# A change to a kernel

A Trainium2 kernel in raw Bass. Each change is traced through the code before it is run; then its result is given, and at the end why.

## The inputs

From the reference program:

~~~python
D_MODEL = 1024
BATCH = 1
SEQ = 512
DEPTH = 2
MEM_LEN = 256
HEAD_DIM = 64
N_SB_HEADS = 12
N_MEM_HEADS = 4
DIL_GROUPS = ((128, 1), (512, 4), (2048, 16))
HEADS_PER_GROUP = 4
N_DIL_HEADS = HEADS_PER_GROUP * len(DIL_GROUPS)
SB_WIDTH = N_SB_HEADS * HEAD_DIM
MEM_WIDTH = N_MEM_HEADS * HEAD_DIM
DIL_WIDTH = N_DIL_HEADS * HEAD_DIM
D_FF = 2816
CONV_WIDTH = 3
Q_BLOCK = 128
N_A_LAYERS = DEPTH // 2
N_B_LAYERS = DEPTH - N_A_LAYERS
EPS = 1e-6
ALIBI_MAX_BIAS = 8.0
kernel_name = "yoco_stickbreaking_dilated_hybrid"
_drawn_inputs = setup_inputs
def setup_inputs(seed: int = 0) -> dict:
    key = jax.random.key(seed)
    ks = jax.random.split(key, 24)
    def w(k, shape, fan_in):
        return jax.random.normal(k, shape, jnp.float32) * fan_in ** -0.5
    def gain(k, shape):
        return 1.0 + 0.02 * jax.random.normal(k, shape, jnp.float32)
    na, nb = N_A_LAYERS, N_B_LAYERS
    return {
        'x': jax.random.normal(ks[0], (BATCH, SEQ, D_MODEL), jnp.float32),
        'mem': jax.random.normal(ks[1], (BATCH, MEM_LEN, D_MODEL), jnp.float32),
        'a_norm_attn': gain(ks[2], (na, D_MODEL)),
        'a_w_in': w(ks[3], (na, D_MODEL, 3 * SB_WIDTH + MEM_WIDTH), D_MODEL),
        'a_w_out': w(ks[4], (na, SB_WIDTH + MEM_WIDTH, D_MODEL), SB_WIDTH + MEM_WIDTH),
        'a_norm_mem': gain(ks[5], (na, D_MODEL)),
        'a_w_mem_kv': w(ks[6], (na, D_MODEL, 2 * MEM_WIDTH), D_MODEL),
        'a_norm_ffn': gain(ks[7], (na, D_MODEL)),
        'a_ffn_up': w(ks[8], (na, D_MODEL, 2 * D_FF), D_MODEL),
        'a_ffn_conv': w(ks[9], (na, CONV_WIDTH, 2 * D_FF), CONV_WIDTH),
        'a_ffn_down': w(ks[10], (na, D_FF, D_MODEL), D_FF),
        'kv_norm': gain(ks[11], (D_MODEL,)),
        'w_kv_shared': w(ks[12], (D_MODEL, 2 * DIL_WIDTH), D_MODEL),
        'b_norm_attn': gain(ks[13], (nb, D_MODEL)),
        'b_w_in': w(ks[14], (nb, D_MODEL, DIL_WIDTH + MEM_WIDTH), D_MODEL),
        'b_w_out': w(ks[15], (nb, DIL_WIDTH + MEM_WIDTH, D_MODEL), DIL_WIDTH + MEM_WIDTH),
        'b_norm_mem': gain(ks[16], (nb, D_MODEL)),
        'b_w_mem_kv': w(ks[17], (nb, D_MODEL, 2 * MEM_WIDTH), D_MODEL),
        'b_norm_ffn': gain(ks[18], (nb, D_MODEL)),
        'b_ffn_up': w(ks[19], (nb, D_MODEL, 2 * D_FF), D_MODEL),
        'b_ffn_conv': w(ks[20], (nb, CONV_WIDTH, 2 * D_FF), CONV_WIDTH),
        'b_ffn_down': w(ks[21], (nb, D_FF, D_MODEL), D_FF),
        'final_norm': gain(ks[22], (D_MODEL,)),
    }
def setup_inputs(seed=0):
    import zlib
    import numpy as np
    out = dict(_drawn_inputs(seed))
    spreads = {}
    factors = {'a_norm_attn': 3.927,
     'a_norm_mem': 8.0,
     'a_norm_ffn': 3.849,
     'kv_norm': 8.0,
     'b_norm_attn': 8.0,
     'b_norm_mem': 8.0,
     'b_norm_ffn': 4.824,
     'final_norm': 2.828}
    for name, (base, spread) in spreads.items():
        noise = np.random.default_rng([zlib.crc32(name.encode()), seed]).standard_normal(out[name].shape)
        drawn = base * np.exp(spread * noise) if base else spread * noise
        out[name] = __import__('jax').numpy.asarray(drawn.astype(out[name].dtype))
    for name, factor in factors.items():
        out[name] = (out[name] * factor).astype(out[name].dtype)
    return out
~~~

## The kernel

This version passes the check below. Parts that the changes do not touch are left out, as marked.

~~~python
from contextlib import ExitStack
import numpy as np
import concourse.bass as bass
from concourse import mybir
F32 = mybir.dt.float32
F32R = mybir.dt.float32r
ALU = mybir.AluOpType
ACT = mybir.ActivationFunctionType
AX_X = mybir.AxisListType.X
P = 128
T = 512
D = 1024
KT = D // P
TT = T // P
M = 256
# ... lines 16 to 18 left out
FF = 2816
FT = FF // P
# ... lines 21 to 24 left out
RAW = 3
# ... lines 26 to 29 left out
N_QMA = 8
# ... lines 31 to 42 left out
C_ALL = 1664
C_R = 5 * P
CS_FROM = C_ID
G_A, G_MA, G_FA, G_KV, G_B, G_MB, G_FB = range(7)
# ... lines 47 to 65 left out
def build(nc, x, mem, a_norm_attn, a_w_in, a_w_out, a_norm_mem, a_w_mem_kv, a_norm_ffn, a_ffn_up, a_ffn_conv,
# ... lines 67 to 69 left out
    with ctx:
        def sb(name, shape, dt=F32):
            return ctx.enter_context(nc.sbuf_tensor(name, shape, dt))
        def sem(name):
            return ctx.enter_context(nc.semaphore(name))
        cs = sb("cs", [P, C_ALL - CS_FROM])
        cr = sb("cr", [P, C_R], F32R)
        hT = sb("hT", [P, KT, T])
        y_hi = sb("y_hi", [P, KT, T], F32R)
        y_lo = sb("y_lo", [P, KT, T], F32R)
# ... lines 80 to 85 left out
        gains = sb("gains", [P, 56])
        conv = sb("conv", [P, 6 * 44])
        rT = sb("rT", [P, T])
        ss = sb("ss", [P, T])
        sq = sb("sq", [P, 2, T])
        st = sb("st", [P, 208])
        banks = [ctx.enter_context(nc.psum_tensor(f"bank{i}", [P, T], F32)) for i in range(8)]
        mem_s = [banks[2], banks[3]]
        TR = banks[7]
        OB = banks[6]
        ZB = (banks[2], banks[3], banks[4], banks[5], banks[7])
        vv_gap = ar[:, 12288:15360].rearrange("p (n x d) -> p n x d", n=4 * TT, x=3)[:, :, 1, :]
        cst_nat = hT[:, 6:8, :].rearrange("p k t -> p (k t)")[:, 0:C_R]
        ident = cs[:, C_ID - CS_FROM:C_ID - CS_FROM + P]
        nones = cs[:, C_NONE - CS_FROM:C_NONE - CS_FROM + P]
        nst_r, ntri_r, mask_r, ident_r, nones_r = (cr[:, c:c + P] for c in (C_NST, C_NTRI, C_MASK, C_ID, C_NONE))
        def gain(norm, k):
            return gains[:, norm * 8 + k:norm * 8 + k + 1]
        oT_hi = ar[:, 0:4096].rearrange("p (k t) -> p k t", k=KT)
        oT_lo = ar[:, 4096:8192].rearrange("p (k t) -> p k t", k=KT)
        ym = ar[:, 0:8192].rearrange("p (l s k t) -> p l s k t", l=2, s=2, k=KT)
# ... lines 107 to 119 left out
        act_hi = ar[:, 0:11264].rearrange("p (k t) -> p k t", k=FT)
        act_lo = ar[:, 11264:22528].rearrange("p (k t) -> p k t", k=FT)
        wx_hi = ar[:, 0:4096].rearrange("p (i d) -> p i d", i=DX)
        wx_lo = ar[:, 4096:8192].rearrange("p (i d) -> p i d", i=DX)
        km = [t[:, 0:1024].rearrange("p (s f t) -> p s f t", s=2, f=2) for t in (am, bm)]
# ... lines 125 to 131 stand in the diff
        ze = af[:, 1024:2048].rearrange("p (b t) -> p b t", b=2)
        spf = af[:, 2048:3072].rearrange("p (b t) -> p b t", b=2)
        wf = af[:, 3072:4096].rearrange("p (b t) -> p b t", b=2)
        pm = af[:, 2048:3072]
        gv = ss[:, 3 * P:4 * P]
        cw_nat = rT
        cw2_nat = ss
        scB = af[:, 0:3840]
        biasB = af[:, 3840:4096]
        qkfs = [qkf, sq[:, 0, :]]
        vTs = [vT, sq[:, 1, :]]
        qms, pmTs = [qm, qmB], [pmT, pmTB]
        own0 = st[:, 24:40].rearrange("p (x h i) -> p x h i", x=2, h=2)
        nmax = st[:, 40:64].rearrange("p (g h r) -> p g h r", g=3, h=2)
        den = st[:, 64:88].rearrange("p (g h r) -> p g h r", g=3, h=2)
        coef = st[:, 88:112].rearrange("p (g h r) -> p g h r", g=3, h=2)
        nmin = st[:, 112:120].rearrange("p (h r) -> p h r", h=2)
        total = st[:, 120:128].rearrange("p (h r) -> p h r", h=2)
        coef0x = st[:, 128:160].rearrange("p (i h r) -> p i h r", i=4, h=2)
        coef0 = st[:, 160:168].rearrange("p (i h) -> p i h", i=4)
        smax = st[:, 168:172]
        ub = af[:, 0:1024].rearrange("p (b t) -> p b t", b=2)
        cb = af[:, 1024:2048].rearrange("p (b t) -> p b t", b=2)
        sg = af[:, 2048:2560]
        prod = af[:, 2560:3072]
        sqn = sq[:, 0, :]
# ... lines 158 to 164 stand in the diff
        evicted = sem("evicted")
        cr_ready, tab_tr, tab_ready = sem("cr_ready"), sem("tab_tr"), sem("tab_ready")
        m_sq, m_var, m_exp, m_norm, m_tr, ym_hi, ym_lo = (sem(n) for n in ("m_sq", "m_var", "m_exp", "m_norm", "m_tr", "ym_hi", "ym_lo"))
        x_tr, h_ready, yhi, ylo, sq_done, ss_add = (sem(n) for n in ("x_tr", "h_ready", "yhi", "ylo", "sq_done", "ss_add"))
        ss_done, r_guess, r_ready = sem("ss_done"), sem("r_guess"), sem("r_ready")
        act_self, dve_self = sem("act_self"), sem("dve_self")
        kq_f, kq_hi, kq_lo = sem("kq_f"), sem("kq_hi"), sem("kq_lo")
        km_hi = sem("km_hi")
        vt_ready, vt_tr, v_hi, v_lo = sem("vt_ready"), sem("vt_tr"), sem("v_hi"), sem("v_lo")
        vv_zero = sem("vv_zero")
        ms_done, mmx, mexp, mpn, mt_done, mpt_hi, mpt_lo, mav, mo_hi, mo_ev = (sem(n) for n in (
            "ms_done", "mmx", "mexp", "mpn", "mt_done", "mpt_hi", "mpt_lo", "mav", "mo_hi", "mo_ev"))
        z_done, ln_done, sp_max, sp_acc, sp_hi, sp_lo, cum_done, w_exp, wt_hi, wt_lo, av_done, o_hi, o_ev = (sem(n) for n in (
            "z_done", "ln_done", "sp_max", "sp_acc", "sp_hi", "sp_lo", "cum_done", "w_exp", "wt_hi", "wt_lo", "av_done",
            "o_hi", "o_ev"))
        f_done = sem("f_done")
        tap_done, conv_half, conv_done, silu_done, prod_done, act_hi_done, act_lo_done, down_done = (sem(n) for n in (
            "tap_done", "conv_half", "conv_done", "silu_done", "prod_done", "act_hi_done", "act_lo_done", "down_done"))
        sc_done, bmax, bexp, co_gather, co_diff, co_exp, co_spread, co_back, scaled, bt_done, pt_hi, pt_lo, bav = (
            sem(n) for n in ("sc_done", "bmax", "bexp", "co_gather", "co_diff", "co_exp", "co_spread", "co_back",
                             "scaled", "bt_done", "pt_hi", "pt_lo", "bav"))
        o_mm, o_sum = sem("o_mm"), sem("o_sum")
        oa_mm, oa_sum = sem("oa_mm"), sem("oa_sum")
        ld_gf, h_tr, h_moved = sem("ld_gf"), sem("h_tr"), sem("h_moved")
        fin_mm, fin_x, fin_var, fin_sq, fin_guess, fin_out, stored = (sem(n) for n in (
# ... lines 190 to 266 left out
        def nb(jj, s):
            return N_ATB + B_TILES.index((jj, s))
# ... lines 269 to 279 left out
            return [(n - N_ATA) // 3 for n in finished(before) if (n - N_ATA) % 3 == 2]
        def pair_v_bank(j):
            return banks[(N_ATA + 3 * j + 2) % 2][:].rearrange("p (k f) -> p k f", k=TT)
        def mem_value(n):
            return 2 * (n // 4) + n % 4 - 2
# ... lines 285 to 291 stand in the diff
        fin_s = st[:, 0:8]
        fin_v0 = st[:, 8:12]
        fin_v = st[:, 12:16]
        fin_l = st[:, 16:20]
        fin_r = st[:, 20:24]
        fin_t = st[:, 24:28]
        fin_u = st[:, 28:32]
        def half(hf):
            return slice(T * hf, T * (hf + 1))
        def y_wait(e, k):
            return Y0[e] + (Y_B.index(("y", k)) if e == 2 else k) + 1
        def ykv_wait(k):
            return Y0[2] + Y_B.index(("kv", k)) + 1
# ... lines 305 to 320 left out
        def tile_source(n):
            if n < N_QMA:
                return cols((a_w_mem_kv, b_w_mem_kv)[n // 4][0], P * (n % 4))
            if n < N_ATA:
                return cols(a_w_in[0], 3 * SBW + P * (n - N_QMA))
# ... lines 326 to 335 left out
                j = B_ORDER[j]
                return (cols(w_kv_shared, P * j), cols(b_w_in[0], P * j), cols(w_kv_shared, SBW + P * j))[s]
            u, e = divmod(n - N_OUTB, KT // 2)
            return b_w_out[0].rearrange("(k u p) f -> u p k f", u=2, p=P)[u][:, :, 2 * P * e:2 * P * (e + 1)]
# ... lines 340 to 354 stand in the diff
                dst = raw[:, m % RAW, :]
                if len(src.shape) == 3:
                    dst = dst.rearrange("p (k f) -> p k f", k=src.shape[1])
                sp.dma_start(dst, src).then_inc(raw_full[m % RAW], 16)
            def ffn_loads(n_up, n_dn, w_up, w_dn):
# ... lines 360 to 363 left out
                with sp.Fori(0, 7) as i:
# ... lines 365 to 369 left out
                if n_dn == N_DNA:
                    with sp.Fori(0, 3) as i:
                        for j in range(6):
                            load(i * 6 + (n_dn + 4 + j), n_dn + 4 + j, w_dn[bass.ds(i * 6 * P + P * (4 + j), P), :])
                else:
                    sp.wait_ge(act_lo_done, FT + 1)
                    sp.dma_start(g_fin, final_norm.partition_broadcast(P)).then_inc(ld_gf, 16)
                    for j in range(4, FT):
                        load(n_dn + j, n_dn + j, w_dn[P * j:P * (j + 1), :])
                        if 6 <= j:
                            sp.wait_ge(h_tr, KT)
                            h_move(j - 6)
            def h_move(n):
                b, c = divmod(n, 4)
                sp.dma_start(h_nat[32 * c:32 * (c + 1), :, :].rearrange("p t (k b q) -> p (t k) b q", k=KT, b=4)[:, :, b, :],
# ... lines 385 to 391 stand in the diff
                load(n, n, tile_source(n))
            ffn_loads(N_UPB, N_DNB, b_ffn_up[0], b_ffn_down[0])
            for t in range(TT):
                for hf in range(2):
                    sp.wait_ge(fin_out, 2 * t + hf + 1)
                    sp.dma_start(out[0, P * t:P * (t + 1), half(hf)], x_nat[:, t, half(hf)]).then_inc(stored, 16)
            sp.wait_ge(stored, 16 * 2 * TT)
        @block.gpsimd
        def _(pool):
            def squares(e):
                for k in range(KT):
                    c = 8 * e + k
                    pool.wait_ge(sq_done, c + 1)
                    if c:
                        pool.wait_ge(ss_add, c)
# ... lines 407 to 412 left out
                    else:
                        ins = nc.gpsimd.tensor_tensor(ss[:], ss[:], sq[:, k % 2, :], ALU.add)
                    ins.then_inc(ss_add, 1)
# ... lines 416 to 418 left out
            for t in range(U + 4):
                if t >= 4:
# ... lines 421 to 425 left out
                    nc.gpsimd.tensor_scalar(ww[:, u % 2, 0, 0:n], wf[:, u % 2, 0:n], 1.0, 0.0,
                                            ALU.mult, ALU.add).then_inc(wt_hi, 1)
                if 1 <= t <= U:
# ... lines 429 to 446 left out
                    nc.gpsimd.tensor_scalar(spb[:, 0, o:o + n], f, 1.0, 0.0, ALU.mult, ALU.add).then_inc(sp_hi, 1)
# ... lines 448 to 451 left out
        def _(act):
            def link(ins):
                selfcount["act"] += 1
                ins.then_inc(act_self, 1)
                act.wait_ge(act_self, selfcount["act"])
            def ring(n, m=None, turn=0):
                m = n if m is None else m
                act.wait_ge(raw_full[m % RAW], turn * 32 + 16 * (m // RAW + 1))
                if m >= SPLIT:
                    act.wait_ge(tile_done, n - (SPLIT - 1))
                nc.scalar.activation(w_hi[:, m % SPLIT, :], raw[:, m % RAW, :], ACT.Copy).then_inc(hi_done, 1)
            def absorb(e, k):
                c = 8 * e + k
                act.wait_ge(h_ready, c + 1)
                g = (G_A, G_FA, G_B, G_FB)[e]
                nc.scalar.activation(y_hi[:, k, :], hT[:, k, :], ACT.Copy, scale=gain(g, k)).then_inc(yhi, 1)
# ... lines 468 to 473 stand in the diff
                nc.scalar.activation(rT[:], newt, ACT.Exp, scale=-0.5).then_inc(r_guess, 1)
            def v_high(iv, dst, src):
                act.wait_ge(vt_tr, iv + 1)
                nc.scalar.activation(dst, src, ACT.Copy).then_inc(v_hi, 1)
# ... lines 478 to 514 stand in the diff
                    act.wait_ge(mt_done, i)
                for qt in range(TT):
                    nc.scalar.activation(pm[:, M * qt:M * (qt + 1)], banks[2 + qt // 2][:, M * (qt % 2):M * (qt % 2) + M],
                                         ACT.Exp, bias=st[:, 8 + qt:9 + qt],
                                         accum_out=st[:, 12 + qt:13 + qt]).then_inc(mexp, 1)
            def mem_pt_high(i):
# ... lines 521 to 523 left out
                for kt in range(2):
                    nc.scalar.activation(pmTs[i // MH][:, 0, kt, :], banks[4 + kt][:], ACT.Copy).then_inc(mpt_hi, 1)
            def mem_o_high(i):
# ... lines 527 to 529 left out
                nc.scalar.activation(oT_hi[r:r + DH, 6 + m // 2, :], OB[0:DH, :], ACT.Copy).then_inc(mo_hi, 1)
# ... lines 531 to 541 left out
            def fill_events(fill):
                for n in finished(fill):
                    j, s = divmod(n - N_ATA, 3)
                    ring(n + 2)
                    if s < 2:
# ... lines 547 to 554 stand in the diff
            qk_high(1, qm[:, 0, 1, :])
            for g in range(6):
                mem_slot(0, g)
                for j in v_due(MEM_FILL, g):
                    pair_v_high(j)
                fill_events(MEM_FILL[g])
            def out_event_a(q, k):
                u, x = divmod(q, KT)
                if k == OUT_KS_A[u][-1]:
                    if x % 2:
                        ring(N_OUTA + q // 2 + 2)
                    if u:
                        absorb(1, x)
            for t in range(U + 5):
# ... lines 569 to 590 left out
                if t >= 5 and (t - 5) % UP == UP - 1:
                    j = (t - 5) // UP
                    act.wait_ge(av_done, t - 4)
                    nc.scalar.activation(oT_hi[:, j, :], OB[:], ACT.Copy).then_inc(o_hi, 1)
            for q, k in OUT_REST:
                out_event_a(q, k)
            def ffn(l, n_up, n_dn):
                def tile(c, n, m, turn, f):
                    if not (isinstance(n, int) and n == n_up):
                        ring(n + 2, m + 2, turn)
                    act.wait_ge(evicted, n + 1 - 22 * l)
                    nc.scalar.activation(cb[:, m % 2, :], ub[:, m % 2, :], ACT.Copy, scale=f).then_inc(tap_done, 1)
                def pair(q, n, m, turn, fa, fg):
# ... lines 604 to 610 left out
                    nc.scalar.activation(act_hi[:, q - FT * l, :] if isinstance(q, int) else
                                         act_hi[:, bass.ds(q - FT * l, 1), :], prod, ACT.Copy).then_inc(act_hi_done, 1)
# ... lines 613 to 633 left out
                if l == 0:
# ... lines 635 to 638 left out
                    for what, k in Y_B:
                        if what == "y":
                            absorb(2, k)
                        else:
                            nc.scalar.activation(ykv_hi[:, k, :], hT[:, k, :], ACT.Copy,
                                                 scale=gain(G_KV, k)).then_inc(yhi, 1)
# ... lines 645 to 667 left out
            def scores(jj):
                g = jj % 3
                for hp in range(2):
                    act.wait_ge(bmax, 2 * jj + hp + 1)
                    for i, (o, w) in enumerate(score_blocks(g, hp)):
                        a, b = (own0[:, 0, hp], own0[:, 1, hp]) if g == 0 else (nmax[:, g, hp], den[:, g, hp])
                        nc.scalar.activation(scB[:, o:o + w], scB[:, o:o + w], ACT.Exp, bias=a[:, i:i + 1],
                                             accum_out=b[:, i:i + 1]).then_inc(bexp, 1)
            def ratios(jp):
                act.wait_ge(co_diff, jp + 1)
                nc.scalar.activation(st[:, 88:112], st[:, 88:112], ACT.Exp).then_inc(co_exp, 1)
            def batch_high(jp, b):
# ... lines 680 to 684 left out
                nc.scalar.activation(pT[pt_buffer(jp, b)][0][:, 0:n], banks[2 + b % 4][:, 0:n], ACT.Copy).then_inc(pt_hi, 1)
            def output_high(jp, b):
                if BATCHES[b][3]:
                    hi, lo, src, hd = out_views(jp, b)
                    act.wait_ge(bav, 8 * jp + b + 1)
                    nc.scalar.activation(hi, src, ACT.Copy).then_inc(o_hi, 1)
# ... lines 691 to 702 left out
            for t in range(TT):
                for hf in range(2):
                    act.wait_ge(fin_x, 2 * t + hf + 1)
                    nc.scalar.activation(sq[:, hf, :], x_nat[:, t, half(hf)], ACT.Square,
                                         accum_out=fin_s[:, 2 * t + hf:2 * t + hf + 1]).then_inc(fin_sq, 1)
# ... lines 708 to 711 left out
                nc.scalar.activation(fin_r[:, t:t + 1], fin_l[:, t:t + 1], ACT.Exp, scale=-0.5).then_inc(fin_guess, 1)
        @block.vector
        def _(dve):
            def link(ins):
                selfcount["dve"] += 1
                ins.then_inc(dve_self, 1)
                dve.wait_ge(dve_self, selfcount["dve"])
            def ring(n, m=None):
                m = n if m is None else m
                dve.wait_ge(hi_done, n + 1)
                nc.vector.tensor_tensor(w_lo[:, m % SPLIT, :], raw[:, m % RAW, :], w_hi[:, m % SPLIT, :].bitcast(F32),
                                        ALU.subtract).then_inc(lo_done, 1)
            def absorb_low(e, k):
                g = (G_A, G_FA, G_B, G_FB)[e]
                dve.wait_ge(yhi, y_wait(e, k))
                nc.vector.scalar_tensor_tensor(out=y_lo[:, k, :], in0=hT[:, k, :], scalar=gain(g, k),
                                               in1=y_hi[:, k, :].bitcast(F32), op0=ALU.mult,
                                               op1=ALU.subtract).then_inc(ylo, 1)
            def rms(e):
# ... lines 731 to 733 left out
                link(nc.vector.tensor_tensor(sqn, sqn, newt, ALU.mult))
                link(nc.vector.tensor_scalar(sqn, sqn, -0.5, 1.5, ALU.mult, ALU.add))
                ins = nc.vector.tensor_tensor(rT[:], rT[:], sqn, ALU.mult)
                ins.then_inc(r_ready, 1)
                dve.wait_ge(r_ready, e + 1)
            def v_low(iv, dst, hi, src):
                dve.wait_ge(v_hi, iv + 1)
                nc.vector.tensor_tensor(dst, src, hi.bitcast(F32), ALU.subtract).then_inc(v_lo, 1)
            nc.vector.memset(st[:, 200:201], EPS).then_inc(dve_self, 1)
            selfcount["dve"] += 1
            dve.wait_ge(m_sq, 2)
            link(nc.vector.tensor_scalar(st[:, 4:6], st[:, 0:2], 1.0 / D, EPS, ALU.mult, ALU.add))
            nc.vector.memset(st[:, 201:202], 0.0).then_inc(m_var, 1)
            dve.wait_ge(m_exp, 1)
            link(nc.vector.tensor_tensor(st[:, 0:2], st[:, 6:8], st[:, 6:8], ALU.mult))
            link(nc.vector.tensor_tensor(st[:, 0:2], st[:, 0:2], st[:, 4:6], ALU.mult))
            link(nc.vector.tensor_scalar(st[:, 0:2], st[:, 0:2], -0.5, 1.5, ALU.mult, ALU.add))
            link(nc.vector.tensor_tensor(st[:, 6:8], st[:, 6:8], st[:, 0:2], ALU.mult))
            for t in range(2):
# ... lines 753 to 775 stand in the diff
                if f >= 2:
                    dve.wait_ge(tile_done, n + 1)
                    if f == 3 or l == 1:
                        dve.wait_ge(vt_tr, 2 * l + f - 2)
                    nc.vector.tensor_copy(m_vT, banks[n % 2][:, 0:M]).then_inc(evicted, 1)
                else:
                    dve.wait_ge(km_hi, 2 * l + f + 1)
                    nc.vector.tensor_tensor(km[l][:, 1, f, :], banks[n % 2][:, 0:M], km[l][:, 0, f, :].bitcast(F32),
                                            ALU.subtract).then_inc(evicted, 1)
            for n in range(8):
                if n:
                    x_tile(n)
                ring(n + 2)
                mem_tile(n)
# ... lines 790 to 798 stand in the diff
                    dve.wait_ge(kq_lo, i)
                nc.vector.scalar_tensor_tensor(out=by_tile(qkfs[l]), in0=tokens(banks[n % 2][:], residues), scalar=scale,
                                               in1=tokens(rT[:], residues), op0=ALU.mult,
                                               op1=ALU.mult).then_inc(evicted, 1)
                dve.wait_ge(evicted, ev_count(n))
                nc.vector.engine_nop().then_inc(kq_f, 1)
            def qk_low(i, dst, hi, l=0):
                dve.wait_ge(kq_hi, i + 1)
                nc.vector.tensor_tensor(dst, qkfs[l], hi.bitcast(F32), ALU.subtract).then_inc(kq_lo, 1)
            def v_float(iv, n, l=0, residues=False):
                dve.wait_ge(tile_done, n + 1)
                dve.wait_ge(vt_tr, iv)
                nc.vector.tensor_tensor(by_tile(vTs[l]), tokens(banks[n % 2][:], residues), tokens(rT[:], residues),
                                        ALU.mult).then_inc(evicted, 1)
            def mem_slot(l, g):
                if g >= 2:
# ... lines 815 to 818 left out
                    nc.vector.tensor_tensor(oT_lo[r:r + DH, 6 + m // 2, :], OB[0:DH, :],
                                            oT_hi[r:r + DH, 6 + m // 2, :].bitcast(F32), ALU.subtract).then_inc(mo_ev, 1)
                if 1 <= g <= MH:
                    i = MH * l + g - 1
                    for kt in range(2):
                        dve.wait_ge(mpt_hi, 2 * i + kt + 1)
                        nc.vector.tensor_tensor(pmTs[l][:, 1, kt, :], banks[4 + kt][:], pmTs[l][:, 0, kt, :].bitcast(F32),
                                                ALU.subtract).then_inc(mpt_lo, 1)
                if g < MH:
# ... lines 828 to 834 left out
                    link(nc.vector.reciprocal(st[:, 16:20], st[:, 12:16]))
                    for qt in range(TT):
                        ins = nc.vector.tensor_scalar(pm[:, M * qt:M * (qt + 1)], pm[:, M * qt:M * (qt + 1)],
                                                      st[:, 16 + qt:17 + qt], None, ALU.mult)
                    ins.then_inc(mpn, 1)
            def pair_v_low(j):
                v_low(4 + j, vv_heads(j, 1), vv_heads(j, 0), by_head(pair_v_bank(j)))
                dve.wait_ge(v_lo, 4 + j + 1)
                nc.vector.engine_nop().then_inc(evicted, 1)
            def fill_events(fill):
                for n in finished(fill):
                    j, s = divmod(n - N_ATA, 3)
                    if s < 2:
                        qk_float(2 + 2 * j + s, n, (QSCALE, 1.0)[s])
                    else:
                        dve.wait_ge(tile_done, n + 1)
                        dve.wait_ge(vt_tr, 4 + j)
                        nc.vector.tensor_tensor(vTs[0], banks[n % 2][:], rT[:], ALU.mult).then_inc(vt_ready, 1)
# ... lines 853 to 860 stand in the diff
            qk_float(1, N_QMA + 1, QSCALE)
            ring(N_QMA + 3)
            qk_low(1, qm[:, 1, 1, :], qm[:, 0, 1, :])
            for g in range(6):
# ... lines 865 to 868 left out
            def out_event_a(q, k):
# ... lines 870 to 879 left out
                nc.vector.tensor_tensor(hT[:, x, :], hT[:, x, :], banks[x % 2][:], ALU.add).then_inc(oa_sum, 1)
                dve.wait_ge(oa_sum, q + 1)
                if u:
                    nc.vector.engine_nop().then_inc(h_ready, 1)
                if x % 2:
                    nc.vector.engine_nop().then_inc(evicted, 1)
# ... lines 886 to 891 left out
            for t in range(U + 5):
                if 2 <= t < U + 2:
# ... lines 894 to 897 left out
                    nc.vector.tensor_tensor(spb[:, 1, o:o + n], sp_f32(u), spb[:, 0, o:o + n].bitcast(F32),
                                            ALU.subtract).then_inc(sp_lo, 1)
                if 4 <= t < U + 4:
# ... lines 901 to 903 left out
                    nc.vector.tensor_tensor(ww[:, u % 2, 1, 0:n], wf[:, u % 2, 0:n], ww[:, u % 2, 0, 0:n].bitcast(F32),
                                            ALU.subtract).then_inc(wt_lo, 1)
# ... lines 906 to 918 left out
                if t >= 5 and (t - 5) % UP == UP - 1:
                    j = (t - 5) // UP
                    dve.wait_ge(o_hi, j + 1)
                    nc.vector.tensor_tensor(oT_lo[:, j, :], OB[:], oT_hi[:, j, :].bitcast(F32),
                                            ALU.subtract).then_inc(o_ev, 1)
            def ffn(l, n_up, n_dn):
                def tile(c, n, m, taps):
                    dve.wait_ge(tile_done, n + 1)
                    if m >= N_UPA + 2:
                        dve.wait_ge(tap_done, c - 1)
                    u, o = ub[:, m % 2, :], cb[:, m % 2, :]
                    nc.vector.tensor_tensor(u, banks[m % 2][:], rT[:], ALU.mult).then_inc(evicted, 1)
                    if not (isinstance(n, int) and n == n_up):
                        ring(n + 2, m + 2)
                    dve.wait_ge(tap_done, c + 1)
                    nc.vector.scalar_tensor_tensor(out=o[:, 1:T], in0=u[:, 0:T - 1], scalar=taps[1], in1=o[:, 1:T],
                                                   op0=ALU.mult, op1=ALU.add).then_inc(conv_half, 1)
                    dve.wait_ge(conv_half, c + 1)
                    nc.vector.scalar_tensor_tensor(out=o[:, 2:T], in0=u[:, 0:T - 2], scalar=taps[0], in1=o[:, 2:T],
                                                   op0=ALU.mult, op1=ALU.add).then_inc(conv_done, 1)
# ... lines 939 to 1017 left out
            def scores(jj):
                jp, g = divmod(jj, 3)
                for hp in range(2):
# ... lines 1021 to 1033 left out
                    dst = own0[:, 0, hp, :] if g == 0 else nmax[:, g, hp, :]
                    nc.vector.tensor_scalar(dst, smax, -1.0, None, ALU.mult).then_inc(bmax, 1)
                    dve.wait_ge(bmax, 2 * jj + hp + 1)
            def coefficients(jp):
# ... lines 1038 to 1043 left out
                for g in range(3):
                    ins = nc.vector.tensor_tensor(coef[:, g], nmin, nmax[:, g], ALU.subtract)
# ... lines 1046 to 1073 left out
            def output_low(jp, b):
                if BATCHES[b][3]:
                    hi, lo, src, hd = out_views(jp, b)
                    dve.wait_ge(o_hi, PAIRS + hd + 1)
                    nc.vector.tensor_tensor(lo, src, hi.bitcast(F32), ALU.subtract).then_inc(o_ev, 1)
            def out_event(q, k):
# ... lines 1080 to 1089 left out
                nc.vector.tensor_tensor(hT[:, x, :], hT[:, x, :], banks[x % 2][:], ALU.add).then_inc(o_sum, 1)
                dve.wait_ge(o_sum, q + 1)
                if u:
                    nc.vector.engine_nop().then_inc(h_ready, 1)
                if x % 2:
                    nc.vector.engine_nop().then_inc(evicted, 1)
# ... lines 1096 to 1108 left out
            def fin_scale(t):
# ... lines 1110 to 1113 left out
                for hf in range(2):
                    nc.vector.tensor_scalar(x_nat[:, t, half(hf)], h_nat[:, t, half(hf)], u, r, ALU.mult,
                                            ALU.mult).then_inc(fin_out, 1)
            for t in range(TT):
                for hf in range(2):
                    dve.wait_ge(fin_mm, 2 * t + hf + 1)
# ... lines 1120 to 1123 left out
                    dve.wait_ge(fin_x, 2 * t + hf + 1)
# ... lines 1125 to 1135 left out
        def _(pe):
            mm = nc.tensor.matmul
            def steps(n, m, ks, y, y_ready=None, width=T):
                bank = banks[m % 2][:, 0:width]
                for k in ks:
                    if y_ready is not None:
                        y_ready(k)
                    w = [t[:, m % SPLIT, P * k:P * (k + 1)] for t in (w_hi, w_lo)]
                    mm(bank, w[0], y[0][:, k, :], start=(k == 0), stop=False)
                    mm(bank, w[0], y[1][:, k, :], start=False, stop=False)
                    last = mm(bank, w[1], y[0][:, k, :], start=False, stop=(k == KT - 1))
                if KT - 1 in ks:
                    last.then_inc(tile_done, 1)
            def tile(n, m, l, y, y_ready=None, width=T):
                pe.wait_ge(lo_done, n + 1)
                if m >= 2:
                    pe.wait_ge(evicted, n - 1 - 22 * l)
                steps(n, m, range(KT), y, y_ready, width)
            def sum_squares(e):
                pe.wait_ge(ss_add, 8 * (e + 1))
                if e:
# ... lines 1157 to 1185 stand in the diff
            def vt_ready_of(iv):
                if 4 <= iv < 10:
                    return vt_ready, iv - 3
                n = (2, 3, 6, 7)[iv] if iv < 4 else nb(iv - 10, 2)
# ... lines 1190 to 1196 stand in the diff
                    last = nc.tensor.transpose(banks[4 + n % 2][:, P * t:P * (t + 1)], x_nat[:, t, P * n:P * (n + 1)], ident)
                last.then_inc(x_tr, 1)
            for n in range(8):
                if n:
# ... lines 1201 to 1216 stand in the diff
                m = i % MH
                r, f = DH * (m % 2), m // 2
                pe.wait_ge(kq_lo, last_q)
                if i:
                    pe.wait_ge(mexp, 4 * i)
                for qt in range(TT):
                    o = banks[2 + qt // 2][:, M * (qt % 2):M * (qt % 2) + M]
                    for s, (a, b) in enumerate(((0, 0), (0, 1), (1, 0))):
# ... lines 1225 to 1227 left out
            def mem_transposes(i):
# ... lines 1229 to 1231 left out
                for kt in range(2):
                    for qt in range(TT):
                        last = nc.tensor.transpose(banks[4 + kt][:, P * qt:P * (qt + 1)],
                                                   pm[:, M * qt + P * kt:M * qt + P * (kt + 1)], ident)
# ... lines 1236 to 1253 left out
            def fill(span):
# ... lines 1255 to 1257 left out
                while s < span[1]:
                    n, k = N_ATA + s // 8, s % 8
                    e = min(span[1], s - k + 8)
                    if k == 0:
                        pe.wait_ge(lo_done, n + 1)
                        pe.wait_ge(evicted, n - 1)
                    steps(n, n, range(k, k + e - s), y)
                    s = e
            def out_step_a(q, k):
# ... lines 1267 to 1270 left out
                if k == ks[0]:
                    pe.wait_ge(lo_done, n + 1)
                    if q < 2:
                        pe.wait_ge(evicted, ev_count(N_OUTA - 2 + q))
# ... lines 1275 to 1355 left out
            def later_sums(u):
                hp, blocks, n = unit(u)[1:]
                dst = ZB[u % 5]
# ... lines 1359 to 1543 left out
~~~

## The check

Each version is built for the chip and then run in the instruction-level simulator with its race detector on. The run must end, and the outputs must be finite and agree with the reference within bounds. A version can fail by a data race, a semaphore race, a deadlock, NaN or inf, wrong values, a read of memory that it has not written, or a refusal by the build. The simulator fills memory that was never written with NaN and refuses most reads of bytes that still belong to an earlier tile.

## Change 1, to the kernel above

~~~diff
--- before.py
+++ after.py
@@ -125,7 +125,10 @@
         vm = [t[:, 1024:2048].rearrange("p (s k f) -> p s k f", s=2, k=2) for t in (am, bm)]
         x_nat = af[:, 0:4096].rearrange("p (t d) -> p t d", t=TT)
         m_nat = hT[:, 0:4, :].rearrange("p k t -> p (k t)").rearrange("p (t d) -> p t d", t=2)
-        m_junk = hT[:, 4:8, :].rearrange("p k t -> p (k t)").rearrange("p (t d) -> p t d", t=2)
+        m_junk = [sq[:].rearrange("p b t -> p (b t)"), hT[:, 4:6, :].rearrange("p k t -> p (k t)")]
+        TAB = banks[5]
+        MT = [(banks[2], banks[3], OB, TR)[k // 2][:, M * (k % 2):M * (k % 2) + M] for k in range(KT)]
+        YM = [0, 2, 1, 3, 4, 6, 5, 7] + [4, 6, 5, 7, 0, 2, 1, 3]
         qkf = af[:, 0:512]
         vT = af[:, 512:1024]
         m_vT = rT[:, 0:M]
@@ -158,7 +161,9 @@
         ykv_hi = ar[:, 11264:15360].rearrange("p (k t) -> p k t", k=KT)
         ykv_lo = ar[:, 15360:19456].rearrange("p (k t) -> p k t", k=KT)
         newt = sq[:, 1, :]
-        ld_cst, ld_mem, ld_x, ld_g, ld_cw = (sem(n) for n in ("ld_cst", "ld_mem", "ld_x", "ld_g", "ld_cw"))
+        ld_id, ld_cst, ld_g, ld_cw = (sem(n) for n in ("ld_id", "ld_cst", "ld_g", "ld_cw"))
+        ld_mem = [sem(f"ld_mem_rows{t}") for t in range(2)]
+        ld_x = [sem(f"ld_x_cols{hf}") for hf in range(2)]
         raw_full = [sem(f"raw_full{i}") for i in range(RAW)]
         hi_done, lo_done = sem("hi_done"), sem("lo_done")
         tile_done = sem("tile_done")
@@ -285,7 +290,6 @@
         Y0 = [0, 8, 16, 32]
         Y_B = [("y", 0)] + [t for k in range(4) for t in (("y", k + 1), ("kv", k))] + \
             [("y", k) for k in range(5, KT)] + [("kv", k) for k in range(4, KT)]
-        YM_BANK = (banks[2], banks[3], OB)
         h_blk = af[:, 0:4096].rearrange("p (c t k q) -> p c t k q", c=4, t=TT, k=KT)
         h_nat = hT[:].rearrange("p k t -> p (k t)").rearrange("p (t d) -> p t d", t=TT)
         g_fin = cs[:, C_D0 - CS_FROM:C_D0 - CS_FROM + D]
@@ -340,15 +344,9 @@
         block = ctx.enter_context(nc.Block())
         @block.sync
         def _(sp):
-            sp.dma_start(cs[:], cst[:, CS_FROM:C_ALL]).then_inc(ld_cst, 16)
-            sp.dma_start(cst_nat, cst[:, 0:C_R]).then_inc(ld_cst, 16)
-            sp.dma_start(m_nat, mem[0].rearrange("(t p) d -> p t d", p=P)).then_inc(ld_mem, 16)
-            for i, g in enumerate((a_norm_attn[0], a_norm_mem[0], a_norm_ffn[0], kv_norm, b_norm_attn[0],
-                                   b_norm_mem[0], b_norm_ffn[0])):
-                sp.dma_start(gv[8 * i:8 * i + 8, :], g.rearrange("(k p) -> k p", p=P)).then_inc(ld_g, 16)
-            for dst, src in ((cw_nat, a_ffn_conv[0]), (cw2_nat, b_ffn_conv[0])):
-                sp.dma_start(dst[0:2 * FT, 0:3 * P].rearrange("f (t p) -> f t p", t=3),
-                             src.rearrange("t (f p) -> f t p", p=P)).then_inc(ld_cw, 16)
+            sp.dma_start(cs[:, 0:2 * P], cst[:, CS_FROM:CS_FROM + 2 * P]).then_inc(ld_id, 16)
+            for t in range(2):
+                sp.dma_start(m_nat[:, t, :], mem[0, P * t:P * (t + 1), :]).then_inc(ld_mem[t], 16)
             def load(n, m, src):
                 if m >= RAW:
                     sp.wait_ge(lo_done, n - (RAW - 1))
@@ -385,7 +383,12 @@
                              h_blk[32 * b:32 * (b + 1), c, :, :, :].rearrange("p t k q -> p (t k) q")).then_inc(h_moved, 16)
             for n in range(N_UPA):
                 if n == 2:
-                    sp.dma_start(x_nat, x[0].rearrange("(t p) d -> p t d", p=P)).then_inc(ld_x, 16)
+                    for hf in range(2):
+                        sp.dma_start(x_nat[:, :, half(hf)],
+                                     x[0, :, half(hf)].rearrange("(t p) d -> p t d", p=P)).then_inc(ld_x[hf], 16)
+                if n == 3:
+                    sp.dma_start(cst_nat, cst[:, 0:C_R]).then_inc(ld_cst, 16)
+                    sp.dma_start(cs[:, 2 * P:C_ALL - CS_FROM], cst[:, CS_FROM + 2 * P:C_ALL]).then_inc(ld_cst, 16)
                 load(n, n, tile_source(n))
             ffn_loads(N_UPA, N_DNA, a_ffn_up[0], a_ffn_down[0])
             for n in range(N_QMB, N_UPB):
@@ -468,6 +471,14 @@
                 if c >= 2:
                     act.wait_ge(ss_add, c - 1)
                 nc.scalar.activation(sq[:, k % 2, :], hT[:, k, :], ACT.Square).then_inc(sq_done, 1)
+            def high_x(k):
+                act.wait_ge(x_tr, k + 1)
+                nc.scalar.activation(y_hi[:, k, :], banks[4 + k % 2][:], ACT.Copy, scale=gain(G_A, k)).then_inc(yhi, 1)
+            def square_x(k):
+                act.wait_ge(h_ready, k + 1)
+                if k >= 2:
+                    act.wait_ge(ss_add, k - 1)
+                nc.scalar.activation(sq[:, k % 2, :], hT[:, k, :], ACT.Square).then_inc(sq_done, 1)
             def rms(e):
                 act.wait_ge(ss_done, e + 1)
                 link(nc.scalar.activation(newt, TR[:], ACT.Ln, scale=-1.0 / D, bias=st[:, 200:201]))
@@ -478,37 +489,55 @@
             def qk_high(i, dst, l=0):
                 act.wait_ge(kq_f, i + 1)
                 nc.scalar.activation(dst, qkfs[l], ACT.Copy).then_inc(kq_hi, 1)
+            for i, g in enumerate((a_norm_attn[0], a_norm_mem[0], a_norm_ffn[0], kv_norm, b_norm_attn[0],
+                                   b_norm_mem[0], b_norm_ffn[0])):
+                act.dma_start(gv[8 * i:8 * i + 8, :], g.rearrange("(k p) -> k p", p=P)).then_inc(ld_g, 16)
+            for dst, src in ((cw_nat, a_ffn_conv[0]), (cw2_nat, b_ffn_conv[0])):
+                act.dma_start(dst[0:2 * FT, 0:3 * P].rearrange("f (t p) -> f t p", t=3),
+                              src.rearrange("t (f p) -> f t p", p=P)).then_inc(ld_cw, 16)
             nc.scalar.preload_act_table_set("natural_log_exp_and_others")
-            act.wait_ge(ld_cst, 32)
-            nc.scalar.activation(cr[:], cst_nat, ACT.Copy).then_inc(cr_ready, 1)
-            act.wait_ge(ld_mem, 16)
-            act.wait_ge(cr_ready, 1)
             for t in range(2):
-                nc.scalar.activation(m_junk[:, t, :], m_nat[:, t, :], ACT.Square, accum_out=st[:, t:t + 1]).then_inc(m_sq, 1)
+                act.wait_ge(ld_mem[t], 16)
+                nc.scalar.activation(m_junk[t], m_nat[:, t, :], ACT.Square, accum_out=st[:, t:t + 1]).then_inc(m_sq, 1)
             act.wait_ge(m_var, 1)
             link(nc.scalar.activation(st[:, 2:4], st[:, 4:6], ACT.Ln))
             nc.scalar.activation(st[:, 6:8], st[:, 2:4], ACT.Exp, scale=-0.5).then_inc(m_exp, 1)
             act.wait_ge(tab_tr, 1)
-            link(nc.scalar.activation(gains[:], TR[:, 0:56], ACT.Copy))
-            nc.scalar.activation(conv[:], TR[:, 64:64 + 264], ACT.Copy).then_inc(tab_ready, 1)
+            link(nc.scalar.activation(gains[:], TAB[:, 0:56], ACT.Copy))
+            nc.scalar.activation(conv[:], TAB[:, 64:64 + 264], ACT.Copy).then_inc(tab_ready, 1)
+            def mem_high(i):
+                l, k = i // KT, YM[i]
+                act.wait_ge(m_tr, k // 2 + 1)
+                same_bank = [j for j in range(i) if YM[j] // 2 == k // 2]
+                if same_bank:
+                    act.wait_ge(ym_lo, same_bank[-1] + 1)
+                nc.scalar.activation(ym[:, l, 0, k, :], MT[k], ACT.Copy, scale=gain((G_MA, G_MB)[l], k)).then_inc(ym_hi, 1)
             ring(0)
-            ring(1)
-            for k in range(KT):
-                act.wait_ge(m_tr, k + 1)
-                for l, g in ((0, G_MA), (1, G_MB)):
-                    nc.scalar.activation(ym[:, l, 0, k, :], YM_BANK[k % 3][:, 0:M], ACT.Copy,
-                                         scale=gain(g, k)).then_inc(ym_hi, 1)
+            for i in range(12):
+                mem_high(i)
+                if i == 3:
+                    ring(1)
             def mem_v_high(iv):
                 l, f = divmod(iv, 2)
                 v_high(iv, vm[l][:, 0, :, P * f:P * (f + 1)], TR[:, 0:M].rearrange("p (k f) -> p k f", k=2))
             for n in range(8):
                 l, f = divmod(n, 4)
+                if n:
+                    high_x(n)
                 ring(n + 2)
                 if f < 2:
                     nc.scalar.activation(km[l][:, 0, f, :], banks[n % 2][:, 0:M], ACT.Copy).then_inc(km_hi, 1)
                 if n in (3, 4, 7):
                     mem_v_high(mem_value(n - 1))
-                absorb(0, n)
+                if n == 0:
+                    high_x(0)
+                square_x(n)
+                if n < 2:
+                    mem_high(2 * n + 12)
+                    mem_high(2 * n + 13)
+                if n == 3:
+                    act.wait_ge(ld_cst, 32)
+                    nc.scalar.activation(cr[:], cst_nat, ACT.Copy).then_inc(cr_ready, 1)
             def mem_exp(i):
                 act.wait_ge(mmx, i + 1)
                 if i:
@@ -547,8 +576,8 @@
                         if j >= 2:
                             act.wait_ge(z_done, UP * (j - 1))
                         qk_high(2 + 2 * j + s, qk[:, j % 2, s, 0, :])
+            mem_v_high(3)
             ring(N_QMA + 2)
-            mem_v_high(3)
             rms(0)
             qk_high(0, qm[:, 0, 0, :])
             ring(N_QMA + 3)
@@ -753,23 +782,28 @@
                 nc.vector.tensor_scalar(m_nat[:, t, :], m_nat[:, t, :], st[:, 6 + t:7 + t], None,
                                         ALU.mult).then_inc(m_norm, 1)
             dve.wait_ge(tab_ready, 1)
+            def mem_low(i):
+                l, k = i // KT, YM[i]
+                dve.wait_ge(ym_hi, i + 1)
+                nc.vector.scalar_tensor_tensor(out=ym[:, l, 1, k, :], in0=MT[k], scalar=gain((G_MA, G_MB)[l], k),
+                                               in1=ym[:, l, 0, k, :].bitcast(F32), op0=ALU.mult,
+                                               op1=ALU.subtract).then_inc(ym_lo, 1)
             ring(0)
-            for k in range(KT):
-                for l, g in ((0, G_MA), (1, G_MB)):
-                    dve.wait_ge(ym_hi, 2 * k + l + 1)
-                    if l == 0:
-                        dve.wait_ge(ym_hi, 2 * k + 2)
-                    nc.vector.scalar_tensor_tensor(out=ym[:, l, 1, k, :], in0=YM_BANK[k % 3][:, 0:M],
-                                                   scalar=gain(g, k), in1=ym[:, l, 0, k, :].bitcast(F32),
-                                                   op0=ALU.mult, op1=ALU.subtract).then_inc(ym_lo, 1)
-                if k == 1:
+            for i in range(12):
+                mem_low(i)
+                if i == 5:
                     ring(1)
             def mem_v_low(iv):
                 l, f = divmod(iv, 2)
                 v_low(iv, vm[l][:, 1, :, P * f:P * (f + 1)], vm[l][:, 0, :, P * f:P * (f + 1)],
                       TR[:, 0:M].rearrange("p (k f) -> p k f", k=2))
             def x_tile(n):
-                dve.wait_ge(x_tr, n + 1)
+                dve.wait_ge(yhi, n + 1)
+                nc.vector.scalar_tensor_tensor(out=y_lo[:, n, :], in0=banks[4 + n % 2][:], scalar=gain(G_A, n),
+                                               in1=y_hi[:, n, :].bitcast(F32), op0=ALU.mult,
+                                               op1=ALU.subtract).then_inc(ylo, 1)
+                if n == 6:
+                    dve.wait_ge(cr_ready, 1)
                 nc.vector.tensor_copy(hT[:, n, :], banks[4 + n % 2][:]).then_inc(h_ready, 1)
             def mem_tile(n):
                 l, f = divmod(n, 4)
@@ -790,9 +824,10 @@
                 if n in (3, 4, 7):
                     mem_v_low(mem_value(n - 1))
                 if n == 0:
-                    dve.wait_ge(m_tr, KT)
                     x_tile(0)
-                absorb_low(0, n)
+                if n < 2:
+                    mem_low(2 * n + 12)
+                    mem_low(2 * n + 13)
             def qk_float(i, n, scale, l=0, residues=False):
                 dve.wait_ge(tile_done, n + 1)
                 if i:
@@ -853,8 +888,8 @@
                     ring(n + 2)
                     if s < 2:
                         qk_low(2 + 2 * j + s, qk[:, j % 2, s, 1, :], qk[:, j % 2, s, 0, :])
+            mem_v_low(3)
             ring(N_QMA + 2)
-            mem_v_low(3)
             rms(0)
             qk_float(0, N_QMA, QSCALE)
             qk_low(0, qm[:, 1, 0, :], qm[:, 0, 0, :])
@@ -1157,29 +1192,30 @@
                     pe.wait_ge(r_ready, e)
                 pe.wait_ge(v_lo, (4, 10, 10, 16)[e])
                 mm(TR[:], nones, ss[:], start=True, stop=True).then_inc(ss_done, 1)
-            pe.wait_ge(ld_cst, 32)
+            pe.wait_ge(ld_id, 16)
             pe.wait_ge(ld_g, 16 * 7)
             pe.wait_ge(ld_cw, 32)
-            nc.tensor.transpose(TR[:, 0:56], gv[0:56, :], ident[0:56, 0:56])
+            nc.tensor.transpose(TAB[:, 0:56], gv[0:56, :], ident[0:56, 0:56])
             for l, nat in enumerate((cw_nat, cw2_nat)):
                 for t in range(3):
                     o = 64 + (3 * l + t) * 2 * FT
-                    last = nc.tensor.transpose(TR[:, o:o + 2 * FT], nat[0:2 * FT, P * t:P * (t + 1)],
+                    last = nc.tensor.transpose(TAB[:, o:o + 2 * FT], nat[0:2 * FT, P * t:P * (t + 1)],
                                                ident[0:2 * FT, 0:2 * FT])
             last.then_inc(tab_tr, 1)
             pe.wait_ge(m_norm, 2)
             for k in range(KT):
-                if k >= 3:
-                    pe.wait_ge(ym_lo, 2 * (k - 2))
                 for t in range(2):
-                    last = nc.tensor.transpose(YM_BANK[k % 3][:, P * t:P * (t + 1)], m_nat[:, t, P * k:P * (k + 1)], ident)
-                last.then_inc(m_tr, 1)
+                    last = nc.tensor.transpose(MT[k][:, P * t:P * (t + 1)], m_nat[:, t, P * k:P * (k + 1)], ident)
+                if k % 2:
+                    last.then_inc(m_tr, 1)
             def v_transpose(iv, count):
                 pe.wait_ge(vt_ready_of(iv)[0], vt_ready_of(iv)[1])
                 src = m_vT if count == 2 else vTs[iv >= 10]
                 dst = banks[(N_ATA + 3 * (iv - 4) + 2) % 2] if 4 <= iv < 10 else TR
                 if iv and dst is TR:
                     pe.wait_ge(v_lo, iv)
+                if iv == 0:
+                    pe.wait_ge(ym_lo, KT + 4)
                 for t in range(count):
                     last = nc.tensor.transpose(dst[:, P * t:P * (t + 1)], src[:, P * t:P * (t + 1)], ident)
                 last.then_inc(vt_tr, 1)
@@ -1190,7 +1226,7 @@
                 return evicted, ev_count(n)
             pe.wait_ge(tab_ready, 1)
             def x_transposes(n):
-                pe.wait_ge(ld_x, 16)
+                pe.wait_ge(ld_x[n // 4], 16)
                 if n >= 2:
                     pe.wait_ge(h_ready, n - 1)
                 for t in range(TT):
@@ -1201,16 +1237,24 @@
                     x_transposes(n)
                 def ready(k):
                     if n == 0:
-                        pe.wait_ge(ym_lo, 2 * k + 2)
+                        pe.wait_ge(ym_lo, YM.index(k) + 1)
+                    if n == 4 and k == 0:
+                        pe.wait_ge(ym_lo, 2 * KT)
                 l = n // 4
-                tile(n, n, 0, (ym[:, l, 0], ym[:, l, 1]), ready, M)
+                pe.wait_ge(lo_done, n + 1)
+                if n >= 2:
+                    pe.wait_ge(evicted, n - 1)
+                steps(n, n, range(KT) if n else YM[0:KT], (ym[:, l, 0], ym[:, l, 1]), ready, M)
                 if n in (3, 4, 7):
                     v_transpose(mem_value(n - 1), 2)
                 if n == 0:
                     x_transposes(0)
             y = (y_hi, y_lo)
-            tile(N_QMA, N_QMA, 0, y, lambda k: pe.wait_ge(ylo, y_wait(0, k)))
+            pe.wait_ge(lo_done, N_QMA + 1)
+            pe.wait_ge(evicted, N_QMA - 1)
+            steps(N_QMA, N_QMA, range(0, 3), y, lambda k: pe.wait_ge(ylo, y_wait(0, k)))
             v_transpose(3, 2)
+            steps(N_QMA, N_QMA, range(3, KT), y, lambda k: pe.wait_ge(ylo, y_wait(0, k)))
             sum_squares(0)
             tile(N_QMA + 1, N_QMA + 1, 0, y)
             def mem_scores(i, km, last_q):
~~~

### Trace

1. Hunks in order.
- H1: `m_junk` becomes `sq` (t=0) and `hT[:,4:6]` (t=1). New `TAB`=bank5, `MT[k]` in banks 2, 3, 6, 7 (two k per bank), order list `YM`.
- H2: new semaphores `ld_id`, `ld_mem[2]`, `ld_x[2]`.
- H3: `YM_BANK` removed.
- H4: SP loads `cs[:,0:256]` on `ld_id` and mem per row block; gain and conv DMAs leave SP.
- H5: x loaded in halves at n==2; `cst_nat` (`hT[:,6:8]`) and the rest of `cs` at n==3 on `ld_cst`.
- H6: ACT `high_x`, `square_x`.
- H7: ACT issues the gain and conv DMAs; `mem_high`; `cr` copy moves to n==3; `absorb(0,n)` removed.
- H8: ACT `mem_v_high(3)` before `ring(10)`.
- H9: DVE `mem_low`; `x_tile` makes `y_lo` from PSUM.
- H10: DVE drops `wait_ge(m_tr, KT)` and `absorb_low(0,n)`.
- H11: DVE `mem_v_low(3)` before `ring(10)`.
- H12: PE uses `TAB`, `MT`; `m_tr` once per bank; `ym_lo` wait at iv 0.
- H13: `ld_x[n // 4]`.
- H14: PE tile 0 takes k in `YM[0:KT]` order; tile 8 split round `v_transpose(3, 2)`.

2. Tile 0 accumulation flags. ks = 0,2,1,3,4,6,5,7. `start=(k == 0)` is issued first, `stop=(k == KT - 1)` last, and `last.then_inc(tile_done, 1)` sits on k=7. `YM.index(k) + 1` gives 1..8 in that order, all l=0. Tile 8 split: start in `range(0, 3)`, increment only in `range(3, KT)`; the transposes between go to bank7, the group is in bank0. The Trainium skill, PSUM, says a first-matmul flag clears bits only in the bank it writes. The sums stay whole.

3. MT banks, ACT against DVE. The Trainium skill, PSUM, counts read against read from two engines in one bank as a collision. `mem_high(i)` waits `ym_lo >= same_bank[-1]+1`. i=2 (k=1, bank2): j=0, needs 1. i=3 (bank3): j=1, needs 2. i=8 (k=4, bank6): j=6, needs 7. i=12 (k=0): j=2, needs 3. i=15 (k=3): j=13, needs 14. `mem_low(i)` waits `ym_hi >= i+1`, so each bank alternates strictly. `m_tr >= k//2+1` is raised after both halves of the bank are written.

4. Later writers of those banks. Bank7: last reads are i=9 and 11; iv 0 waits `ym_lo >= 12`, covering `mem_low(11)` and through `ym_hi` `mem_high(11)`. Banks 2, 3, 6: PE waits `ym_lo >= 16` at n==4, before `mem_scores`. Tiles 4..7 read l=1, covered by that wait. `ym` reads for tiles 1..3 follow tile 0's waits.

5. `TAB` = bank5, next written by `x_transposes(1)`, which follows `pe.wait_ge(tab_ready, 1)`. `tab_ready` is on the `conv` copy, after the linked `gains` copy. Closed. The values of `C_ID`, `C_NONE` are left out; `ident` starts at column 0 since `CS_FROM = C_ID`, inside the `ld_id` load.

6. Banks 4/5 for x. PE writes (`x_tr`), ACT `high_x(k)` waits `x_tr >= k+1`, DVE waits `yhi >= n+1` and reads twice, `h_ready` sits on the copy, PE waits `h_ready >= n-1` before reuse. The `scalar_tensor_tensor` is an earlier read on the in-order DVE queue. One PSUM input only, fp32. Column half: n//4 = 0 for columns 0..511, 1 for 512..1023, matching `half(hf)`.

7. `hT` overwrites by `x_tile`. n=0 overwrites `m_nat`, read by PE transposes. The removed `m_tr` wait is replaced: `x_tr` comes from later PE work, and `mem_low(7)` needed `ym_hi` 8, hence `m_tr` 4. n=4,5 overwrite `m_junk[1]`, behind `m_sq` 2. n=6,7 overwrite `cst_nat` (640 floats: `hT[:,6]` and 128 of `hT[:,7]`), behind `cr_ready` at n==6. The `cst_nat` DMA no longer overlaps the junk, which ends at index 6.

8. `sq` as junk. `square_x(0)` rewrites `sq[:,0]` on ACT after `m_var`, which DVE raises after `m_sq >= 2`. Ordered. `ld_cst >= 32` is the full sum of two DMAs; `ld_g` 112 and `ld_cw` 32 likewise.

9. Readers of the late `cs` part and `cr`. `cr_ready` precedes `x_tile(6)`, hence `ylo` 7 and 8 and `h_ready` 7; PE waits `ylo` up to 8 in tile 8 before `sum_squares(0)` and attention. All later PE reads are behind `ld_cst` 32. `m_vT` (in `rT`) and `ss` overwrite the conv tables only after `tab_ready`-dependent work.

10. Deadlock, start. SP: loads 0,1, x, 2, constants, then load 3 waits `lo_done >= 1`. DVE `ring(0)` needs ACT `ring(0)`, needing load 0. ACT i=0..3 need `ym_lo` up to 2; ACT `ring(1)` follows i=3; DVE `ring(1)` follows i=5. ACT i=6 needs `ym_lo` 5, i=11 needs 8. All reachable.

11. Loop n=0. ACT `ring(2)`: the value of `SPLIT` is left out; `ring(1)` before any tile and `ring(n+2)` imply a wait on at most `tile_done >= n+1`. Tile 0 needs `lo_done` 1, `ym_lo` 8: met. ACT copies km, `high_x(0)` waits `x_tr` 1, issued by PE after tile 0. DVE: `ring(2)`, `mem_tile(0)`, `x_tile(0)`, `mem_low(12)`. ACT `square_x(0)` waits `h_ready` 1, given before DVE blocks on `ym_hi` 13. No cycle.

12. n=1. PE `x_transposes(1)`, tile 1 (`lo_done` 2). ACT `high_x(1)`, `ring(3)`; DVE `x_tile(1)`, `ring(3)`, `mem_tile(1)`, `mem_low(14,15)`. `raw_full` for 3 needs `lo_done` 1. Runs through.

13. n=3 and 4. DVE `mem_tile(3)` waits `vt_tr >= 1`; PE issues iv 0 after tile 3, needing `evicted` from tile 2 and `ym_lo` 12: met. `x_transposes(4)` needs `h_ready` 3. ACT n=3 reaches `cr` after `square_x(3)`, which needs `ss_add` 2 from pool; DVE is not needed beyond `x_tile(3)`. Tile 4 needs `evicted` 3, `ym_lo` 16. Iv 1 waits `v_lo` 1, from `mem_v_low(0)` at n=3.

14. n=7 and tile 8. Iv 2 after tile 7; `mem_tile(7)` waits `vt_tr >= 3`, then evicts. PE tile 8 needs `lo_done` 9 (DVE `ring(8)` at n=6), `evicted` 7, `ylo` 1..3. Iv 3 needs tile 7's eviction and `v_lo` 3, both in DVE n=7. ACT `mem_v_high(3)` waits `vt_tr` 4, then `ring(10)` waits on tile 8, which PE finishes with `ylo` 8 already given. `sum_squares(0)` needs `v_lo` 4, from `mem_v_low(3)`. Closed.

15. The km copy on ACT relies on `ring(n+2)`'s `tile_done` wait as before; the added `high_x(n)` precedes it and removes nothing. `gains` reads on ACT follow the link; on DVE, `tab_ready`. DMAs from ACT are plain fp32 copies, legal for that queue per the Trainium skill, DMA: Bandwidth & Descriptors.

16. No fault follows from the printed lines. The riskiest new access is PE's transpose into bank7 at iv 0 while `MT[6]`, `MT[7]` are read, closed by `pe.wait_ge(ym_lo, KT + 4)`; next is `x_tile(6)` over `cst_nat`, closed by `cr_ready`. The forecast is a pass, with an unseen-line race as the residual risk.

Verdict before the run: it passes the check (chance of passing: 77 in 100).

### Result

The version passed the check.

## Why change 1 passed

A near version failed with a data race:

~~~text
PsumBankConflict: PSUM bank conflict (core 0): DVE READ(bank2) and the earlier Activation READ(bank2) both use PSUM bank 2, partitions 0-31, and nothing orders them: the earlier instruction is Activation instruction #18 and engine DVE is only synchronized with Activation instructions through #17.
Prior Instruction I-876 : ACT Activation wait:S[m_tr]>=1 out=[dt.float32r@ar_set+256:[[22528, 128], [1, 256]]] in=[dt.float32@bank2_set+256:[[512, 128], [1, 256]], 0, dt.float32@gains_set+9:[[56, 128], [1, 1]], 0] func=ActivationFunctionType.Copy  update:S[ym_hi]++1
[cut]
~~~

From that version to this one (the hunks that bear on the fault; 8 others are left out):

~~~diff
--- before.py
+++ after.py
@@ -129,5 +129,5 @@
         TAB = banks[5]
         MT = [(banks[2], banks[3], OB, TR)[k // 2][:, M * (k % 2):M * (k % 2) + M] for k in range(KT)]
-        YM_B = [6, 7, 4, 5, 2, 3, 0, 1]
+        YM = [0, 2, 1, 3, 4, 6, 5, 7] + [4, 6, 5, 7, 0, 2, 1, 3]
         qkf = af[:, 0:512]
         vT = af[:, 512:1024]
@@ -504,14 +506,16 @@
             link(nc.scalar.activation(gains[:], TAB[:, 0:56], ACT.Copy))
             nc.scalar.activation(conv[:], TAB[:, 64:64 + 264], ACT.Copy).then_inc(tab_ready, 1)
-            def mem_high(l, k):
+            def mem_high(i):
+                l, k = i // KT, YM[i]
                 act.wait_ge(m_tr, k // 2 + 1)
+                same_bank = [j for j in range(i) if YM[j] // 2 == k // 2]
+                if same_bank:
+                    act.wait_ge(ym_lo, same_bank[-1] + 1)
                 nc.scalar.activation(ym[:, l, 0, k, :], MT[k], ACT.Copy, scale=gain((G_MA, G_MB)[l], k)).then_inc(ym_hi, 1)
             ring(0)
-            for k in range(KT):
-                mem_high(0, k)
-                if k == 3:
+            for i in range(12):
+                mem_high(i)
+                if i == 3:
                     ring(1)
-            for k in YM_B[0:4]:
-                mem_high(1, k)
             def mem_v_high(iv):
                 l, f = divmod(iv, 2)
@@ -775,16 +783,15 @@
                                         ALU.mult).then_inc(m_norm, 1)
             dve.wait_ge(tab_ready, 1)
-            def mem_low(l, k):
-                dve.wait_ge(ym_hi, KT * l + (YM_B.index(k) if l else k) + 1)
+            def mem_low(i):
+                l, k = i // KT, YM[i]
+                dve.wait_ge(ym_hi, i + 1)
                 nc.vector.scalar_tensor_tensor(out=ym[:, l, 1, k, :], in0=MT[k], scalar=gain((G_MA, G_MB)[l], k),
                                                in1=ym[:, l, 0, k, :].bitcast(F32), op0=ALU.mult,
                                                op1=ALU.subtract).then_inc(ym_lo, 1)
             ring(0)
-            for k in range(KT):
-                mem_low(0, k)
-                if k == 5:
+            for i in range(12):
+                mem_low(i)
+                if i == 5:
                     ring(1)
-            for k in YM_B[0:4]:
-                mem_low(1, k)
             def mem_v_low(iv):
                 l, f = divmod(iv, 2)
~~~

The weak place is `MT`, which packs two k into one PSUM bank that both ACT and DVE read. The Trainium skill, PSUM, gives the rule: two engines in one bank and quadrant collide, read against read and on disjoint columns included. The message applies the same rule.

The near version had no ACT wait on `ym_lo` in `mem_high`. I-876 reads `bank2_set+256` with `gains_set+9` (`G_MA` × 8 + 1), so it is `mem_high(0, 1)` on `MT[1]`. The DVE read is likely `mem_low(0, 0)` on `MT[0]`. That read waits only for `ym_hi >= 1`, which fits "synchronized with Activation instructions through #17", while #18 reads the other half of bank2.

Here `act.wait_ge(ym_lo, same_bank[-1] + 1)` closes the gap. k=1 is i=2 and waits for `ym_lo >= 1`, the end of `mem_low(0)`. `dve.wait_ge(ym_hi, i + 1)` orders the other direction, so the two engines alternate in each bank. The order `YM` lets ACT read bank3 in the meantime; the wait without that order is not run.

In the kernel before the change, each `YM_BANK` bank held one k at a time. `dve.wait_ge(ym_hi, 2 * k + 2)` held DVE until both ACT reads had ended, and PE's `ym_lo` wait guarded reuse of the bank. The pass is a simulator result; the chip is not run.

The trace in hindsight. Step 3 decided it; its values 1, 2, 7, 3 and 14 recount correctly. Step 16 ranked bank7 as the riskiest access, while the near version's fault sits at step 3's wait.

Three steps hold a false statement:
- Step 9, "hence `ylo` 7 and 8": `x_tile(6)` raises `ylo` to 7 before `dve.wait_ge(cr_ready, 1)`, so only `ylo` 8 and `h_ready` 7 and 8 follow it. PE waits for 8, so the conclusion stands.
- Step 10, "i=11 needs 8": k=7 has j = 5, 7, 9, so it needs 10, which is still reachable.
- Step 15, "the added `high_x(n)` precedes it": this holds for n >= 1 only. At n=0 `high_x(0)` follows the km copy, as step 11 has it, and it removes no wait there either.

Steps 11, 14 and 15 rested on the unprinted `SPLIT`. Step 5 names unprinted constant offsets, but `CS_FROM = C_ID` places `ident` without them. The pass settles the doubt about `SPLIT` and the unseen-line race for the simulator only.

To carry over. When a change packs two tiles into one PSUM bank that ScalarE and VectorE both read, check that each engine's read waits for the other engine's previous read of that bank, in both directions. Disjoint columns do not protect the pair.
